# A change to a kernel

A Trainium2 kernel in raw Bass. Each change is traced through the code before it is run; then its result is given, and at the end why.

## The inputs

From the reference program:

~~~python
D_MODEL = 1024
BATCH = 1
SEQ = 512
DEPTH = 2
GRID_W = 64
CTX_LEN = 256
N_EVEN = (DEPTH + 1) // 2
N_ODD = DEPTH // 2
EPS = 1e-6
ML_HEADS = 4
ML_DK = 64
ML_DV = 128
ML_CHUNK = 64
SC_WIDTH = D_MODEL // 2
CONV_K = 3
HYB_SIZES = (ML_HEADS * ML_DK, ML_HEADS * ML_DK, ML_HEADS * ML_DV, ML_HEADS * ML_DV, 4 * ML_HEADS, SC_WIDTH, SC_WIDTH, SC_WIDTH)
HYB_IN = sum(HYB_SIZES)
HYB_OUT = ML_HEADS * ML_DV + SC_WIDTH
ATT_HEADS = 16
KV_HEADS = 4
HEAD_DIM = 64
ATT_IN = (ATT_HEADS + 2 * KV_HEADS) * HEAD_DIM
Q_BLOCK = 128
ROPE_THETA = 10000.0
MLP_HIDDEN = 4 * D_MODEL
DEPTH_2 = 1
CHUNK = 64
N_MEM = 256
SB_HEADS = 8
SB_HEAD_DIM = 64
SB_WIDTH = SB_HEADS * SB_HEAD_DIM
SB_BLOCK = 128
CONV_CH = 256
CONV_WIDTH = 31
SSM_CH = 256
SSM_GROUP = 16
SSM_GROUPS = SSM_CH // SSM_GROUP
SSM_STATE = 64
MIX_WIDTH = SB_WIDTH + CONV_CH + SSM_CH
IN_PROJ = 3 * SB_WIDTH + 2 * CONV_CH + SSM_CH
XA_HEADS = 4
XA_HEAD_DIM = D_MODEL // XA_HEADS
XA_WIDTH = XA_HEADS * XA_HEAD_DIM
def setup_inputs(seed=0):
    out = dict(first_inputs(seed))
    for name, value in second_inputs(seed + 1).items():
        if name != "x":
            out[name + "_2"] = value
    return out
def setup_inputs(seed=0):
    import zlib
    import numpy as np
    out = dict(_drawn_inputs(seed))
    spreads = {}
    factors = {'mlstm_norm_g': 6.261,
     'q_norm_g': 8.0,
     'k_norm_g': 8.0,
     'norm_mix_g_2': 6.666,
     'sb_q_norm_g_2': 8.0,
     'sb_k_norm_g_2': 8.0,
     'conv_dw_b_2': 7.826,
     'conv_ln_g_2': 8.0,
     'conv_ln_b_2': 8.0,
     'ssm_lam_re_2': 8.0,
     'ssm_lam_im_2': 3.111,
     'ssm_log_dt_2': 4.075,
     'ssm_b_re_2': 4.426,
     'ssm_b_im_2': 4.128,
     'ssm_c_re_2': 4.698,
     'ssm_c_im_2': 4.089,
     'branch_norm_g_2': 7.237,
     'norm_xa_g_2': 8.0,
     'norm_mem_g_2': 8.0,
     'xa_q_norm_g_2': 8.0,
     'xa_k_norm_g_2': 8.0,
     'norm_ffn_g_2': 8.0}
    for name, (base, spread) in spreads.items():
        noise = np.random.default_rng([zlib.crc32(name.encode()), seed]).standard_normal(out[name].shape)
        drawn = base * np.exp(spread * noise) if base else spread * noise
        out[name] = __import__('jax').numpy.asarray(drawn.astype(out[name].dtype))
    for name, factor in factors.items():
        out[name] = (out[name] * factor).astype(out[name].dtype)
    return out
~~~

## The kernel

This version passes the check below. Parts that the changes do not touch are left out, as marked.

~~~python
from contextlib import ExitStack
import numpy as np
import concourse.bass as bass
from concourse import mybir
F32 = mybir.dt.float32
F32R = mybir.dt.float32r
ALU = mybir.AluOpType
ACT = mybir.ActivationFunctionType
AX = mybir.AxisListType
P = 128
D = 1024
KC = D // P
NCTX = 256
NX = 512
NT = NCTX + NX
EPS = 1e-6
# ... lines 17 to 21 left out
ATT_HEADS, KV_HEADS, HEAD_DIM = 16, 4, 64
# ... lines 23 to 25 left out
RING = 4
# ... lines 27 to 30 left out
ADA_CHUNKS = 48
ADA_FIRST = 16
ADA_PE = 8
C_ONE, C_ID, C_ROT, C_BLK, C_MF, C_MB, C_TRI, C_NEG, C_MS = range(9)
N_CONST = 9
def column_numbers(spec):
    at, numbers = 0, {}
    for name, n in spec:
        numbers[name] = at
        at += n
    numbers["total"] = at
    return numbers
PC = column_numbers([("ada_b", 96), ("n1g", 16), ("n2g", 16), ("conv_w", 12), ("mn_g", 4), ("gate_b", 4),
# ... lines 44 to 49 stand in the diff
    p += [("q0", "A")] * 2 + [("k0", "A")] * 2 + [("v0", "W")] * 4 + [("o0", "A")] * 4
    p += [("gc0", "A"), ("u0", "V"), ("gb0", "A")] * 4 + [("gate0", "V")]
# ... lines 52 to 61 left out
PLAN = _plan()
def first(kind, nth=0):
    at = [i for i, (k, _) in enumerate(PLAN) if k == kind]
    return at[nth]
T_OUT1 = first("out1")
# ... lines 67 to 69 left out
def block_program(nc, wstream, adastream, xin, mem, cvec, pcols, consts, ropes, ssm_b, ssm_c, small, out):
    stack = ExitStack()
    with stack:
        sems = {}
        def S(name):
            if name not in sems:
                sems[name] = stack.enter_context(nc.semaphore(name))
            return sems[name]
        base = nc.sbuf_base + (-nc.sbuf_base) % 64
        at = [base]
        def sb(name, shape, dt=F32, offset=None):
            size = 4 * int(np.prod(shape[1:]))
            if offset is None:
                offset = at[0]
                at[0] += size + (-size) % 32
            assert offset + size <= nc.sbuf_usable_end, (name, offset, size)
            return nc.alloc_sbuf_tensor_at(name, shape, dt, offset=offset)
        X = sb("X", [P, KC, NT])
        ha_at = at[0]
        HA = sb("HA", [P, 4, 2, NT], F32R)
        hb_at = at[0]
        HB = sb("HB", [P, 4, 2, NT], F32R)
        RAW = sb("RAW", [P, RAW_RING, TILE])
# ... lines 93 to 98 stand in the diff
        MOD = sb("MOD", [P, 2, ADA_CHUNKS, 2])
        MODQ = sb("MODQ", [P, 24])
        CV = sb("CV", [P, KC, 2])
        CVE = sb("CVE", [P, KC, 2])
        AT = sb("AT", [P, KC, 2])
        AS = sb("AS", [P, 6, 2, ML_HEADS])
        prm_at = at[0]
        at[0] += 24 * KC * 4
        ZERO = sb("ZERO", [P, 2])
        EPSC = sb("EPSC", [P, 2])
        LNC = sb("LNC", [P, 2])
        arena = at[0]
# ... lines 111 to 121 left out
        PS = nc.alloc_psum_tensor("PS", [P, 8, 512], F32)
        def const(i, rows=P, cols=P):
            return CST[0:rows, i, 0:cols]
        def pc(col, n=1, rows=P):
            return PCT[0:rows, col:col + n]
        def H(k):
            return (HA if k < 4 else HB)[:, k % 4]
# ... lines 129 to 139 left out
        for _, who in PLAN:
# ... lines 141 to 151 left out
        MB = sb("MB", [P, 2, 2, 512], offset=hb_at)
        EM = sb("EM", [P, 2, 2, 512], offset=hb_at + 8192)
        DT = sb("DT", [P, 4, 512], offset=hb_at + 16384)
# ... lines 155 to 157 left out
        NUM = sb("NUM", [P, 2, 512], offset=arena + 67840)
        CS = sb("CS", [P, 2, NX], offset=ada_at)
# ... lines 160 to 181 stand in the diff
        HSPLIT += [(QH[:, c, :], QL[:, c, :]) for c in range(8)]
        ROPED = [sum(x[4] for x in HJOBS[:j]) for j in range(len(HJOBS) + 1)]
        SLOTS = 11
        SMALL = sb("SMALL", [P, 1536], offset=ada_at)
        PRM = sb("PRM", [P, 24, KC], offset=prm_at)
        KM = sb("KM", [P, KC, NCTX], offset=arena)
# ... lines 188 to 198 left out
        CH = sb("CH", [P, 2, NX + 32], offset=arena + 49152)
# ... lines 200 to 227 left out
        def prm(i, c=None):
            return PRM[:, i, :] if c is None else PRM[:, i, c:c + 1]
# ... lines 230 to 260 left out
        UNITS = [unit_steps(u) for u in range(2 * ML_HEADS)]
# ... lines 262 to 264 left out
        for u in range(len(UNITS)):
            more = u + 1 < len(UNITS)
# ... lines 267 to 275 left out
        def _(sp):
            def load(dst, src, name):
                sp.dma_start(dst, src).then_inc(S(name), 16)
            def ada(i, q=0, stride=0):
                if not isinstance(q, int) or i >= ADA_FIRST + ADA_RING:
                    sp.wait_ge(S("ada_done"), 2 * stride * q + 2 * (i - ADA_PE - ADA_RING + 1))
                load(ADA[:, i % ADA_RING, :], adastream[q * stride + i], f"ada_in{i % ADA_RING}")
            def weights(t, q=0):
                if t >= RAW_RING or not isinstance(q, int):
                    sp.wait_ge(S("w_lo"), q * 16 + t - RAW_RING + 1)
# ... lines 286 to 309 left out
            sp.wait_ge(S("ada_done"), 2 * (2 * ADA_CHUNKS - ADA_PE))
            load(CS[:, :, :], ropes, "ropes_in")
            def stretch(t, end):
                if (end - t) // 16 > 0:
                    with sp.Fori(0, (end - t) // 16) as q:
                        for j in range(16):
                            weights(t + j, q)
# ... lines 317 to 327 stand in the diff
            load(X[:, :, 0:NCTX], ssm_b, "b_in")
            stretch(T_U2 + 8, T_OUT2 + RING)
            sp.wait_ge(S("tile_done"), T_OUT2)
            load(CC[:, :, :, :], ssm_c, "c2_in")
            stretch(T_OUT2 + RING, LAST_TILE)
            for m in range(KC):
                sp.wait_ge(S("x_new"), of_norm("2c", "x_new", m + 1))
                sp.dma_start(out[:, m, :], X[:, m, NCTX:NT]).then_inc(S("out_done"), 16)
            sp.wait_ge(S("out_done"), 16 * KC)
        @block.gpsimd
        def _(pool):
            def low(t, q=0):
                pool.wait_ge(S("w_hi"), q * 4 + t + 1)
                pool.tensor_tensor(HL[:, t % RING, 1, :], RAW[:, t % RAW_RING, :],
                                   HL[:, t % RING, 0, :].bitcast(F32), ALU.subtract).then_inc(S("w_lo"), 1)
# ... lines 343 to 348 left out
                for j in range(t, end):
                    low(j)
# ... lines 351 to 358 stand in the diff
                linked[0] += 1
                ins.then_inc(S("pool_link"), 1)
# ... lines 361 to 367 stand in the diff
            pool.tensor_copy(prm(R_W7C), prm(R_COS))
            link(pool.tensor_copy(prm(R_W7S), prm(R_SIN)))
            wide = 1
            while wide < P:
                wc = prm(R_W7C).unsqueeze(2).to_broadcast([P, KC, wide])
                ws = prm(R_W7S).unsqueeze(2).to_broadcast([P, KC, wide])
# ... lines 374 to 391 left out
            for c in range(KC):
# ... lines 393 to 405 left out
                tt(im, im, PTM[:, :], ALU.subtract).then_inc(S("turned"), 1)
# ... lines 407 to 409 left out
        def _(pe):
# ... lines 411 to 445 left out
            def gemm_pair(t, regions, src, q=0, nk=KC, ready=None):
                pe.wait_ge(S("w_lo"), q * per["T"] + t + 2)
                banks_free(t, q)
                banks_free(t + 1, q)
                for k in range(nk):
                    ready(k)
                    a = src(k)
                    for tt in (t, t + 1):
                        for wp, ap in ((0, 0), (0, 1), (1, 0)):
                            for r in regions:
                                lo, hi = REG[r]
                                mm = pe.matmul(bank(tt % 2, r), HL[:, tt % RING, wp, k * P:(k + 1) * P], a[:, ap, lo:hi],
                                               start=(k == 0 and (wp, ap) == (0, 0)),
                                               stop=(k == nk - 1 and (wp, ap) == (1, 0)))
                        if k == nk - 1:
                            mm.then_inc(S("tile_done"), 1)
# ... lines 462 to 485 left out
            def norm_ready(n):
                def ready(k):
# ... lines 488 to 491 left out
            def mlp(layer, t0, regions):
                nid = f"{layer}b"
                def quarter(q):
# ... lines 495 to 497 left out
                    for j in range(8):
                        def ready(k):
# ... lines 500 to 505 left out
            def mlstm():
# ... lines 507 to 541 left out
                for u, steps in enumerate(UNITS):
# ... lines 543 to 546 left out
                    for i, (b, d, lo, hi, _) in enumerate(steps):
# ... lines 548 to 557 left out
                        pe.matmul(den, const(C_ONE), w, start=opens, stop=ends).then_inc(S("summed"), 1)
                        if u % 2 and d == 1 and b + 2 < 6:
                            scores(u, b + 2)
                        for at_, what in ((0, 0), (1, 1), (4, "sum"), (8, 2), (9, 3)):
                            if in_unit(u, at_) != i:
# ... lines 563 to 565 left out
                                    square_sum(u - 1)
                            elif u + 1 < len(UNITS):
# ... lines 568 to 574 stand in the diff
                                   CV[:, k, v:v + 1].to_broadcast([P, P]), const(C_ID), start=True, stop=True)
            mm.then_inc(S("c_rows"), 1)
# ... lines 577 to 579 left out
            ready = norm_ready("0a")
# ... lines 581 to 592 left out
            ready = None
            gemm_pair(t, "cx", H, ready=lambda k: pe.wait_ge(S("mix0_lo"), 2 * (k + 1) if k < 4 else 5 + k))
# ... lines 595 to 611 left out
            def head_rotate(j):
# ... lines 613 to 617 left out
                pe.matmul(PS[:, 6, :], const(C_ROT), HJOBS[j][2], start=True, stop=True).then_inc(S("hn_rot"), 1)
            for i in range(1, SLOTS + 2):
                if i < SLOTS:
                    gemm(t, "cx" if i < 3 else "x", H)
                    t += 1
                for j, job in enumerate(HJOBS):
                    if job[0] == i - 1:
                        head_sum(j)
                for j, job in enumerate(HJOBS):
# ... lines 627 to 690 stand in the diff
            mlp(1, t, "x")
            t += 64
            def head_sums(hd, j):
                name = hd.name
                slot, parts, n, m, _ = hd.jobs[j]
# ... lines 696 to 704 left out
            ready = norm_ready("2a")
# ... lines 706 to 772 left out
            def stick(h):
# ... lines 774 to 778 left out
                for i in (3, 2, 1, 0):
# ... lines 780 to 783 left out
                    pe.matmul(PS[:, i, lo:lo + P], const(C_ID), const(C_MS), start=False, stop=True,
                              skip_group_check=True).then_inc(S("sb_logits"), 1)
# ... lines 786 to 789 left out
                for i in (3, 2, 1, 0):
                    pe.wait_ge(S("sb_softplus"), 4 * h + 4 - i)
                    for j in range(i, 4):
                        mm = pe.matmul(PS[:, i, j * P:NX], const(C_TRI if j == i else C_NEG),
                                       SPB[:, SB_OFF[j]:SB_OFF[j] + NX - j * P], start=False, stop=True,
                                       skip_group_check=True)
# ... lines 796 to 798 left out
                for i in (3, 2, 1, 0):
                    pe.wait_ge(S("sb_weights"), 4 * h + 4 - i)
                    mm = pe.matmul(PS[p, 6, i * P:NX], VS[:, i, h * 64:h * 64 + 64],
                                   AB[:, h % 2, SB_OFF[i]:SB_OFF[i] + NX - i * P], start=(i == 3), stop=(i == 0),
                                   skip_group_check=True)
# ... lines 804 to 882 left out
            def group(t, q, n, before):
# ... lines 884 to 886 left out
                for j in range(8):
                    def ready(k):
# ... lines 889 to 896 left out
        def _(act):
            def high(t, q=0):
# ... lines 899 to 922 left out
            def norm(n, regions, bias):
                act.activation(LNC[:, 0:1], EPSC[:, 0:1], ACT.Ln).then_inc(S("ln_table"), 1)
# ... lines 925 to 931 left out
                act.activation(RS[:, lo:hi], RS[:, lo:hi], ACT.Exp, scale=-0.5).then_inc(S("norm_rsqrt"), 1)
# ... lines 933 to 969 left out
            act.activation(prm(R_DT), pc(PC["ldt"], KC), ACT.Exp).then_inc(S("prm_act"), 1)
            act.wait_ge(S("prm_dve"), 1)
            act.activation(prm(R_MAG), prm(R_T0), ACT.Exp).then_inc(S("prm_act"), 1)
# ... lines 973 to 979 stand in the diff
                square("0a", k, 0, NT, f"x_in{k // 2}", 32)
            act.wait_ge(S("c_rows"), 1)
            act.activation(CB[:, :, :], PS[:, 0:4, :].rearrange("p (v b) n -> p v (b n)", v=2),
                           ACT.Copy).then_inc(S("c_rows_read"), 1)
            for t in range(AHEAD):
                high(t)
# ... lines 986 to 1008 left out
            act.activation(SCR[:, :, :], SCR[:, :, :], ACT.Exp, scale=-1.0).then_inc(S("gate_exp"), 1)
            act.wait_ge(S("gate_exp"), 1)
            act.activation(SCR[:, :, :], SCR[:, :, :], ACT.Ln, bias=1.0).then_inc(S("gate_exp"), 1)
            def broadcast(u, i):
# ... lines 1013 to 1016 left out
                dst = (MB if i < 2 else EM)[:, u % 2, i % 2, 0:n]
# ... lines 1018 to 1031 left out
            def rsqrt_h(u):
# ... lines 1033 to 1036 left out
                act.activation(E2[:, 0:n], E2[:, 0:n], ACT.Exp, scale=-0.5).then_inc(S("h_rsqrt"), 1)
            def high_h(u):
                lo, hi = REG["cx"[u % 2]]
                act.wait_ge(S("h_out"), u + 1)
# ... lines 1041 to 1047 stand in the diff
                for i, (b, d, lo, hi, diag) in enumerate(steps):
                    n = STEP0[u] + i
# ... lines 1050 to 1083 left out
            for i in range(4):
                act.activation(HB[:, i, 0, :], CO[:, i, :], ACT.Copy).then_inc(S("conv_hi"), 1)
# ... lines 1086 to 1097 left out
            def head_rsqrt(j):
# ... lines 1099 to 1104 left out
                act.activation(HR[:, j % 2, 0:hi - lo], HR[:, j % 2, 0:hi - lo], ACT.Exp,
                               scale=-0.5).then_inc(S("hn_rsqrt"), 1)
            for i in range(1, SLOTS + 3):
                if i < SLOTS:
                    tile(t)
                    for j, (slot, r, dst, g, _) in enumerate(HJOBS):
                        if slot != i:
                            continue
                        src = bank(t % 2, r)
# ... lines 1114 to 1121 left out
                for j, job in enumerate(HJOBS):
                    if job[0] == i - 1:
                        head_rsqrt(j)
                for j, job in enumerate(HJOBS):
# ... lines 1126 to 1150 stand in the diff
                t += 1
            norm("1b", "x", shift((1, 3)))
            act.wait_ge(S("norm_hi"), of_norm("1b", "hi", KC))
            for k in range(KC):
                square("2m", k, 0, NCTX, "mem_in", 16)
# ... lines 1156 to 1158 left out
            def head_evac(hd, t, s, reg="x"):
                j = max(i for i in range(len(hd.jobs)) if hd.first_square[i] <= s)
                _, parts, n, _, _ = hd.jobs[j]
                dst, g = parts[s - hd.first_square[j]]
# ... lines 1163 to 1170 left out
            def heads_rsqrt(hd, j):
                _, _, n, _, dim = hd.jobs[j]
# ... lines 1173 to 1177 left out
                act.activation(hd.hr[:, j % 2, 0:n], hd.hr[:, j % 2, 0:n], ACT.Exp,
                               scale=-0.5).then_inc(S(hd.name + "_rsqrt"), 1)
            norm("2a", "cx", lambda k, c: None)
            for i in range(2):
                tile(t)
                act.activation(UU[:, i, :], bank(t % 2, "x"), ACT.Copy).then_inc(S("free_A"), 1)
                t += 1
            for i in range(2):
                tile(t)
# ... lines 1187 to 1193 stand in the diff
                    head_evac(HEADS2, t, s, "x" if i < 8 else "c")
                    s += 1
                    t += 1
                elif i < SLOTS2:
                    for _ in range(4):
                        tile(t)
                        t += 1
                for j, job in enumerate(HEADS2.jobs):
# ... lines 1202 to 1208 left out
                if i == 16:
# ... lines 1210 to 1212 left out
                    act.activation(HT2[:, 1, :], HT2[:, 1, :], ACT.Exp, scale=-0.5).then_inc(S("cv_rsqrt"), 1)
# ... lines 1214 to 1222 left out
            for g in range(4):
                act.wait_ge(S("bt_done"), g + 1)
                act.activation(BT[:, g // 2, 4 * (g % 2):4 * (g % 2) + 4, :],
                               PS[:, 4 + g % 2, :].rearrange("p (c n) -> p c n", n=P), ACT.Copy).then_inc(S("bt_ready"), 1)
# ... lines 1227 to 1234 left out
            for h in range(SB_HEADS):
# ... lines 1236 to 1246 left out
                act.activation(ab, ab, ACT.Exp, scale=-1.0).then_inc(S("sb_ln"), 1)
                act.wait_ge(S("sb_ln"), 2 * h + 1)
                act.activation(ab, ab, ACT.Ln, bias=1.0).then_inc(S("sb_ln"), 1)
                for i in (3, 2, 1, 0):
                    act.wait_ge(S("sb_args"), 4 * h + 4 - i)
                    act.activation(ab[:, SB_OFF[i]:SB_OFF[i] + NX - i * P], PS[:, i, i * P:NX],
                                   ACT.Exp).then_inc(S("sb_weights"), 1)
# ... lines 1254 to 1279 left out
            for k in range(8):
# ... lines 1281 to 1285 left out
                act.activation(H(m)[:, 0, NCTX:NT], TA[:, k % 2, :], ACT.Copy,
                               scale=pc(PC["brg"] + m)).then_inc(S("mix_hi"), 1)
# ... lines 1288 to 1349 left out
        def _(dve):
# ... lines 1351 to 1414 left out
            def mlp(layer, t0, regions, next_norm):
                lo, hi = span(regions)
                free0 = freed_by["V"][t0]
                def quarter(q):
                    def low(j):
                        dve.wait_ge(S(f"hid_v{layer}"), q * 8 + j + 1)
                        dve.wait_ge(S(f"hid_hi{layer}"), q * 8 + j + 1)
                        dve.tensor_tensor(HID[:, j, 1, lo:hi], T2[:, j % 2, lo:hi],
                                          HID[:, j, 0, lo:hi].bitcast(F32), ALU.subtract).then_inc(S(f"hid_ready{layer}"), 1)
# ... lines 1424 to 1430 left out
                    for m in range(8):
# ... lines 1432 to 1438 left out
                        if layer == 0 and m == 7:
                            dve.wait_ge(S("ada_done"), q * 24 + 2 * (60 - ADA_PE))
                            columns = MOD[:, 1, :, :].rearrange("p n c -> p (n c)")
                            dst = columns[:, 24 * q:24 * q + 24] if isinstance(q, int) else columns[:, bass.ds(q * 24, 24)]
                            dve.tensor_copy(dst, MODQ[:, :]).then_inc(S("mod_copied"), 1)
# ... lines 1444 to 1453 left out
            def ada(i, q=0, stride=0):
# ... lines 1455 to 1461 left out
                for v in range(2):
                    col = 2 * i + v
                    dst = columns[:, col:col + 1] if i < ADA_CHUNKS else MODQ[:, col - 2 * ADA_CHUNKS:col - 2 * ADA_CHUNKS + 1]
# ... lines 1465 to 1467 left out
                    dve.tensor_tensor_reduce(ADJ[:, :], tile, CB[:, v, :], 1.0, 0.0, ALU.mult, ALU.add,
                                             dst).then_inc(S("ada_done"), 1)
            def modulation(layer, lo, hi):
                n = hi - lo
                b = pc(PC["ada_b"] + layer * ADA_CHUNKS + lo, n).unsqueeze(2).to_broadcast([P, n, 2])
                src = MOD[:, layer, lo:hi, :]
                if (layer, lo) == (0, 0):
                    dve.wait_ge(S("ada_pe_done"), ADA_PE)
                    src = PS[:, 4, 0:2 * n].rearrange("p (n c) -> p n c", c=2)
                else:
                    dve.wait_ge(S("ada_done"), 2 * (layer * ADA_CHUNKS + hi - ADA_PE))
                link(dve.tensor_tensor(MOD[:, layer, lo:hi, :], src, b, ALU.add))
            def gains(layer, mod, col):
                g = pc(col, KC).unsqueeze(2).to_broadcast([P, KC, 2])
# ... lines 1482 to 1488 stand in the diff
            def ts(out, a, x, y, op0, op1):
                return dve.tensor_scalar(out, a, x, y, op0, op1)
            def tt(out, a, b, op):
                return dve.tensor_tensor(out, a, b, op)
            tt(prm(R_T0), lr, prm(R_DT), ALU.mult).then_inc(S("prm_dve"), 1)
            ts(PCT[:, PC["qs8"]:PC["qs8"] + 1], pc(PC["sbqg"]), 0.125, None, ALU.mult, ALU.bypass)
            link(tt(prm(R_TH), li, prm(R_DT), ALU.mult))
# ... lines 1496 to 1499 left out
            src = prm(R_TH)
            for x in part:
                link(dve.scalar_tensor_tensor(prm(R_T1), prm(R_T3), -float(x), src, ALU.mult, ALU.add))
                src = prm(R_T1)
# ... lines 1504 to 1510 left out
            tt(prm(R_T0), lr, lr, ALU.mult)
            link(tt(prm(R_T3), li, li, ALU.mult))
            link(tt(prm(R_T0), prm(R_T0), prm(R_T3), ALU.add))
            dve.reciprocal(prm(R_T0), prm(R_T0))
            tt(prm(R_FR), prm(R_AR), lr, ALU.mult)
            tt(prm(R_FI), prm(R_AI), lr, ALU.mult)
            tt(prm(R_T2), prm(R_AI), li, ALU.mult)
            link(tt(prm(R_T3), prm(R_AR), li, ALU.mult))
# ... lines 1519 to 1530 stand in the diff
            dve.wait_ge(S("c_rows_read"), 1)
            for i in range(ADA_PE, ADA_FIRST):
# ... lines 1533 to 1587 left out
            def scan(dst, src, op, d):
# ... lines 1589 to 1593 left out
                for sl, n in parts:
                    other = ZERO[0:4, 0:1].to_broadcast([4, n]) if op == ALU.add else src[:, sl]
                    link(dve.tensor_tensor_scan(dst[:, sl], src[:, sl], other, start, op, op))
                    start = dst[:, 0:1]
            for d in range(2):
                scan(SCR[:, d], G[:, 2 * d + 1], ALU.add, d)
            dve.tensor_tensor(G[:, 0:4:2, :], G[:, 0:4:2, :], SCR[:, :, :], ALU.subtract).then_inc(S("gate_rows"), 1)
            dve.wait_ge(S("gate_rows"), 1)
            for d in range(2):
                scan(G[:, 2 * d + 1], G[:, 2 * d], ALU.max, d)
# ... lines 1604 to 1611 stand in the diff
                dve.wait_ge(S("summed"), STEP0[u + 1])
                if u:
# ... lines 1614 to 1648 left out
            def low_h(u):
                lo, hi = REG["cx"[u % 2]]
                dve.wait_ge(S("h_hi"), u + 1)
                dve.tensor_tensor(HA[:, u // 2, 1, lo:hi], E1[:, 0:hi - lo], HA[:, u // 2, 0, lo:hi].bitcast(F32),
                                  ALU.subtract).then_inc(S("mix0_lo"), 1)
            def mask(n):
# ... lines 1655 to 1663 left out
                dve.tensor_tensor(MD[:, i % 2, :], MB[:, u % 2, d, diag - j0:diag - j0 + P],
                                  const(C_MF if d == 0 else C_MB), ALU.add).then_inc(S("diag"), 1)
# ... lines 1666 to 1693 left out
            for i in range(4):
                dve.wait_ge(S("conv_hi"), i + 1)
                dve.tensor_tensor(HB[:, i, 1, :], CO[:, i, :], HB[:, i, 0, :].bitcast(F32),
                                  ALU.subtract).then_inc(S("mix0_lo"), 1)
# ... lines 1698 to 1715 left out
            def head_scale(j):
                _, r, dst, _, _ = HJOBS[j]
# ... lines 1718 to 1720 left out
                refined(dst, dst, HR[:, j % 2, 0:n], HEAD_DIM).then_inc(S("hn_scaled"), 1)
            def head_rope(j):
                _, r, dst, _, rope = HJOBS[j]
# ... lines 1724 to 1729 left out
                dve.tensor_tensor(dst, dst, HT[:, 1, :], ALU.add).then_inc(S("hn_roped"), 1)
                dve.wait_ge(S("hn_roped"), ROPED[j] + 1)
            def head_low(j):
                dve.wait_ge(S("hn_high"), j + 1)
                hi, lo = HSPLIT[j]
                dve.tensor_tensor(lo, HJOBS[j][2], hi.bitcast(F32), ALU.subtract).then_inc(S("hn_low"), 1)
# ... lines 1736 to 1743 left out
                    head_low(i - 4)
            va, vl = (v[:, :, :].rearrange("p b (k d) -> p b k d", d=64) for v in (VA, VL))
# ... lines 1746 to 1752 stand in the diff
                src = PS[:, 2 * (u % 2):2 * (u % 2) + 2, :].rearrange("p b n -> p (b n)")[:, 0:NT]
# ... lines 1754 to 1788 stand in the diff
            for k in range(KC):
                acc_square("2m", k, 0, NCTX)
# ... lines 1791 to 1795 left out
            def heads_scale(hd, j):
                _, parts, n, _, dim = hd.jobs[j]
# ... lines 1798 to 1832 left out
            def taps(n):
                for k in range(tap[0], min(tap[0] + n, CONV_W)):
                    for c in range(2):
                        w = pc(PC["dww"] + c * CONV_W + k)
                        src = CH[:, c, k:k + NX]
# ... lines 1838 to 2077 left out
    at = 0
# ... lines 2079 to 2099 left out
    for at, name in ((PC["qg"], "q_norm_g"), (PC["kg"], "k_norm_g"), (PC["sbqg"], "sb_q_norm_g_2"), (PC["sbkg"], "sb_k_norm_g_2")):
        put(at, np.concatenate([x[name][0]] * 2)[:, None])
    for at, name in ((PC["mixg"], "norm_mix_g_2"), (PC["dwb"], "conv_dw_b_2"), (PC["lng"], "conv_ln_g_2"),
                     (PC["lnb"], "conv_ln_b_2"), (PC["brg"], "branch_norm_g_2"), (PC["xag"], "norm_xa_g_2"),
                     (PC["memg"], "norm_mem_g_2"), (PC["xqg"], "xa_q_norm_g_2"), (PC["xkg"], "xa_k_norm_g_2"),
                     (PC["ffng"], "norm_ffn_g_2"), (PC["lamr"], "ssm_lam_re_2"), (PC["lami"], "ssm_lam_im_2"),
                     (PC["ssd"], "ssm_d_2")):
# ... lines 2107 to 2177 left out
~~~

## The check

Each version is built for the chip and then run in the instruction-level simulator with its race detector on. The run must end, and the outputs must be finite and agree with the reference within bounds. A version can fail by a data race, a semaphore race, a deadlock, NaN or inf, wrong values, a read of memory that it has not written, or a refusal by the build. The simulator fills memory that was never written with NaN and refuses most reads of bytes that still belong to an earlier tile.

## Change 1, to the kernel above

~~~diff
--- before.py
+++ after.py
@@ -44,6 +44,7 @@
            ("qg", 1), ("kg", 1), ("mixg", 8), ("sbqg", 1), ("sbkg", 1), ("dww", 62), ("dwb", 2),
            ("lng", 2), ("lnb", 2), ("brg", 8), ("xag", 8), ("memg", 8), ("xqg", 2), ("xkg", 2),
            ("ffng", 8), ("qs8", 1), ("lamr", 8), ("lami", 8), ("ldt", 8), ("ssd", 2)])
+ONCE = {n: i + 1 for i, n in enumerate(("eps_set", "prm_ready", "c_silu", "a_cols", "v_split", "att_fixed"))}
 PLAN = []
 def _plan():
     p = []
@@ -93,6 +94,7 @@
         HL = sb("HL", [P, RING, 2, TILE], F32R)
         ada_at = at[0]
         ADA = sb("ADA", [P, ADA_RING, TILE])
+        cb_at = at[0]
         CB = sb("CB", [P, 2, D])
         CST = sb("CST", [P, N_CONST, P])
         PCT = sb("PCT", [P, PC["total"]])
@@ -160,22 +162,37 @@
         QH = sb("QH", [P, KC, NX], F32R, offset=arena)
         QL = sb("QL", [P, KC, NX], F32R, offset=arena + 16384)
         QA = sb("QA", [P, KC, NX], offset=arena + 16384)
-        KH = sb("KH", [P, 2, NT], F32R, offset=arena + 32768)
-        KL = sb("KL", [P, 2, NT], F32R, offset=arena + 38912)
-        KA = sb("KA", [P, 2, NT], offset=arena + 38912)
+        KHL = sb("KHL", [P, KV_HEADS, NT], F32R, offset=arena + 32768)
+        KH = sb("KH", [P, 2, NT], F32R, offset=arena + 63488)
+        KL = sb("KL", [P, 2, NT], F32R, offset=cb_at)
+        KA = sb("KA", [P, 2, NT], offset=cb_at)
         VH = sb("VH", [P, 6, KV_HEADS, P], F32R, offset=arena + 45056)
         VL = sb("VL", [P, 6, 256], F32R, offset=arena + 57344)
         VA = sb("VA", [P, 6, 256], offset=arena + 57344)
         HSQ = sb("HSQ", [P, 2, NX], offset=arena + 45056)
         HR = sb("HR", [P, 2, NX], offset=arena + 49152)
         HT = sb("HT", [P, 2, NX], offset=arena + 53248)
-        PH = sb("PH", [P, 2, NX], F32R, offset=ada_at)
-        PL = sb("PL", [P, 2, NX], F32R, offset=ada_at + 4096)
-        PA = sb("PA", [P, 2, NX], offset=ada_at + 4096)
-        RC = sb("RC", [P, NX], offset=arena + 63488)
-        RD = sb("RD", [64, NX], offset=arena + 65536)
-        MR = sb("MR", [P, NX], F32R, offset=arena + 65536)
-        SM = sb("SM", [P, ATT_HEADS * 4], offset=arena + 67584)
+        PH01 = sb("PH01", [P, 2, 2, 256], F32R, offset=ada_at)
+        PL01 = sb("PL01", [P, 2, 2, 256], F32R, offset=ada_at + 4096)
+        PA01 = sb("PA01", [P, 2, 2, 256], offset=ada_at + 4096)
+        PH2 = sb("PH2", [P, 2, NT], F32R, offset=hb_at + 12288)
+        PL2 = sb("PL2", [P, 2, NT], F32R, offset=hb_at + 18432)
+        PA2 = sb("PA2", [P, 2, NT], offset=hb_at + 18432)
+        PROBS = [(PH01[:, i], PL01[:, i], PA01[:, i]) for i in range(2)]
+        PROBS += [(PH2[:, :, 0:256], PL2[:, :, 0:256], PA2[:, :, 0:256])]
+        QB = sb("QB", [P, 3, NX], F32R, offset=arena + 63488)
+        QC = sb("QC", [P, 3, NX], F32R, offset=cb_at)
+        RC = sb("RC", [P, NX], offset=cb_at + 6144)
+        RD = sb("RD", [64, NX], offset=arena + 69632)
+        SM = sb("SM", [P, ATT_HEADS * 4], F32R, offset=arena + 71680)
+        IDR = sb("IDR", [P, P], F32R, offset=arena + 71936)
+        def key_row(kv, kb):
+            s = 3 * kv + kb // 2
+            return H(s // 2)[:, s % 2, kb % 2 * P:(kb % 2 + 1) * P]
+        def kv_of(n):
+            return 2 * (n // 8) + n % 2
+        def halves(x):
+            return x.rearrange("p (a b) -> p a b", a=2)
         HJOBS = [(1 + c, r, KA[:, c, REG[r][0]:REG[r][1]], PC["kg"], r == "x") for c in range(2) for r in "xc"]
         HJOBS += [(3 + c, "x", QA[:, c, :], PC["qg"], True) for c in range(8)]
         HSPLIT = [(KH[:, c, REG[r][0]:REG[r][1]], KL[:, c, REG[r][0]:REG[r][1]]) for c in range(2) for r in "xc"]
@@ -317,11 +334,30 @@
                     t += (end - t) // 16 * 16
                 for j in range(t, end):
                     weights(j)
-            stretch(t, 116)
+            stretch(t, T_OUT1 + RING + 1)
             sp.wait_ge(S("norm_scaled"), of_norm("1a", "scaled", KC))
             load(X[:, :, 0:NCTX], mem, "mem_in")
-            stretch(116, T_OUT1 + 8)
-            sp.wait_ge(S("att_low"), ATT_HEADS)
+            def move(dst, src, name):
+                sp.dma_start(dst.bitcast(F32), src.bitcast(F32)).then_inc(S(name), 16)
+            sp.wait_ge(S("hn_low"), 4)
+            for kv in range(KV_HEADS):
+                p, c = slice(64 * (kv % 2), 64 * (kv % 2) + 64), kv // 2
+                move(KHL[0:64, kv, :], KH[p, c, :], "k_in")
+                move(KHL[64:P, kv, :], KL[p, c, :], "k_in")
+                for i in range(3):
+                    s = 3 * kv + i
+                    move(H(s // 2)[0:64, s % 2, 0:256], KH[p, c, 256 * i:256 * i + 256], "k_in")
+            sp.wait_ge(S("k_in"), 16 * 5 * KV_HEADS)
+            for n in range(ATT_HEADS):
+                p, c = slice(64 * (n % 2), 64 * (n % 2) + 64), n // 2
+                sp.wait_ge(S("hn_low"), 4 + c + 1)
+                if n >= 3:
+                    sp.wait_ge(S("att_scores"), 6 * (n - 2))
+                move(QB[0:64, n % 3, :], QH[p, c, :], f"q_in{n % 3}")
+                move(QB[64:P, n % 3, :], QH[p, c, :], f"q_in{n % 3}")
+                move(QC[0:64, n % 3, :], QL[p, c, :], f"q_in{n % 3}")
+            stretch(T_OUT1 + RING + 1, T_OUT1 + 8)
+            sp.wait_ge(S("att_low"), ATT_HEADS // 2)
             load(SMALL[:, :], small, "small_in")
             stretch(T_OUT1 + 8, T_U2 + 8)
             sp.wait_ge(S("norm_scaled"), of_norm("2a", "scaled", KC))
@@ -351,8 +387,8 @@
             lows(0, T_OUT1 + AHEAD)
             for g in range(6 * ATT_HEADS):
                 pool.wait_ge(S("att_ph"), g + 1)
-                pool.tensor_tensor(PL[:, g % 2, :], PA[:, g % 2, :], PH[:, g % 2, :].bitcast(F32),
-                                   ALU.subtract).then_inc(S("att_prob"), 1)
+                high, rest, full = PROBS[g % 3]
+                pool.tensor_tensor(rest, full, high.bitcast(F32), ALU.subtract).then_inc(S("att_prob"), 1)
             lows(T_OUT1 + AHEAD, T_OUT2 + AHEAD)
             linked = [0]
             def link(ins):
@@ -361,7 +397,7 @@
                 pool.wait_ge(S("pool_link"), linked[0])
             def tt(out, a, b, op):
                 return pool.tensor_tensor(out, a, b, op)
-            pool.wait_ge(S("prm_ready"), 1)
+            pool.wait_ge(S("dve_once"), ONCE["prm_ready"])
             pool.wait_ge(S("tile_done"), T_OUT2)
             pool.memset(TC[:, :, 0:1], 1.0)
             pool.memset(TS_[:, :, 0:1], 0.0)
@@ -568,7 +604,7 @@
                                 broadcast(u + 1, what)
                 square_sum(len(UNITS) - 1)
             pe.wait_ge(S("params_in"), 32)
-            pe.wait_ge(S("c_silu"), 1)
+            pe.wait_ge(S("dve_once"), ONCE["c_silu"])
             for v in range(2):
                 for k in range(KC):
                     mm = pe.matmul(PS[:, 2 * v + k // 4, k % 4 * P:(k % 4 + 1) * P],
@@ -627,64 +663,67 @@
                     if job[0] == i - 2:
                         head_rotate(j)
             pe.wait_ge(S("hn_low"), len(HJOBS))
-            pe.wait_ge(S("v_split"), 1)
+            pe.wait_ge(S("dve_once"), ONCE["v_split"])
+            pe.wait_ge(S("k_in"), 16 * 5 * KV_HEADS)
+            pe.wait_ge(S("dve_once"), ONCE["att_fixed"])
             def att_rows(n, b):
-                u, c, p = 4 * n + b, n // 2, slice(64 * (n % 2), 64 * (n % 2) + 64)
+                u = 4 * n + b
+                if b == 0:
+                    pe.wait_ge(S(f"q_in{n % 3}"), 48 * (n // 3 + 1))
                 if u >= 2:
                     pe.wait_ge(S("att_max"), u - 1)
                 for bk, lo, hi in ((0, 0, 512), (1, 512, NT)):
-                    mm = pe.matmul(PS[:, 2 * (u % 2) + bk, 0:hi - lo], QH[p, c, b * P:(b + 1) * P],
-                                   KH[p, c // 4, lo:hi], start=True, stop=True)
+                    mm = pe.matmul(PS[:, 2 * (u % 2) + bk, 0:hi - lo], QB[:, n % 3, b * P:(b + 1) * P],
+                                   KHL[:, kv_of(n), lo:hi], start=True, stop=True)
                 mm.then_inc(S("att_rows"), 1)
             def att_turn(n):
                 pe.wait_ge(S("att_max"), 4 * n + 4)
-                if n >= 2:
-                    pe.wait_ge(S("att_out"), n - 1)
                 for b in range(4):
-                    mm = pe.matmul(PS[0:1, 6 + n % 2, b * P:(b + 1) * P], SM[:, 4 * n + b:4 * n + b + 1],
-                                   const(C_ID), start=True, stop=True)
+                    at_ = 256 + b % 2 * P
+                    mm = pe.matmul(PS[0:1, 1 + 2 * (b // 2), at_:at_ + P], SM[:, 4 * n + b:4 * n + b + 1],
+                                   IDR[:, :], start=True, stop=True)
                 mm.then_inc(S("att_turn"), 1)
             def att_scores(n, kb):
-                g, c, p = 6 * n + kb, n // 2, slice(64 * (n % 2), 64 * (n % 2) + 64)
+                g, kv = 6 * n + kb, kv_of(n)
                 if g >= 2:
                     pe.wait_ge(S("att_exp"), g - 1)
-                keys = slice(kb * P, (kb + 1) * P)
                 dst = PS[:, 4 + g % 2, :]
-                pe.matmul(dst, KH[p, c // 4, keys], QH[p, c, :], start=True, stop=False)
-                pe.matmul(dst, KH[p, c // 4, keys], QL[p, c, :], start=False, stop=False)
-                pe.matmul(dst, KL[p, c // 4, keys], QH[p, c, :], start=False, stop=False)
+                pe.matmul(dst, KHL[:, kv, kb * P:(kb + 1) * P], QB[:, n % 3, :], start=True, stop=False)
                 if kb == 0:
                     pe.wait_ge(S("att_shift"), n + 1)
-                ones = VH[64:65, 0, 0, 64:65].to_broadcast([1, P])
-                pe.matmul(dst, ones, MR[64:65, :], start=False, stop=True).then_inc(S("att_scores"), 1)
-            def att_values(n, kb):
-                g, j = 6 * n + kb, n % 2
-                kv = 2 * (n // 8) + j
+                pe.matmul(dst, key_row(kv, kb), QC[:, n % 3, :], start=False, stop=True).then_inc(S("att_scores"), 1)
+            def att_values(g):
+                n, kb = g // 6, g % 6
+                kv = kv_of(n)
+                high, rest, _ = PROBS[g % 3]
+                if kb == 0 and n >= 2:
+                    pe.wait_ge(S("att_out"), n - 1)
+                dst = halves(PS[:, 6 + n % 2, :])
+                pe.wait_ge(S("att_ph"), g + 1)
+                pe.matmul(dst, VH[:, kb, kv, :], high, start=(kb == 0), stop=False)
+                pe.matmul(halves(PS[0:64, 6 + n % 2, :]), VL[:, kb, 64 * kv:64 * kv + 64], high,
+                          start=False, stop=(kb == 5), skip_group_check=True)
                 pe.wait_ge(S("att_prob"), g + 1)
-                dst = PS[:, 6 + n % 2, :]
-                pe.matmul(dst, VH[:, kb, kv, :], PH[:, g % 2, :], start=(kb == 0), stop=False)
-                pe.matmul(PS[0:64, 6 + n % 2, :], VL[:, kb, 64 * kv:64 * kv + 64], PH[:, g % 2, :],
-                          start=False, stop=(kb == 5), skip_group_check=True)
-                pe.matmul(dst, VH[:, kb, kv, :], PL[:, g % 2, :], start=False,
-                          stop=(kb == 5)).then_inc(S("att_values"), 1)
+                pe.matmul(dst, VH[:, kb, kv, :], rest, start=False, stop=(kb == 5)).then_inc(S("att_values"), 1)
             for b in range(4):
                 att_rows(0, b)
             att_turn(0)
-            for n in range(ATT_HEADS):
-                for kb in range(6):
-                    att_scores(n, kb)
-                    if kb >= 2:
-                        att_values(n, kb - 2)
-                    elif n:
-                        att_values(n - 1, kb + 4)
-                    if n + 1 < ATT_HEADS:
-                        if kb < 4:
-                            att_rows(n + 1, kb)
-                        elif kb == 4:
-                            att_turn(n + 1)
-            att_values(ATT_HEADS - 1, 4)
-            att_values(ATT_HEADS - 1, 5)
-            gemm_pair(t, "x", H, ready=lambda k: pe.wait_ge(S("att_low"), 2 * k + 2))
+            for b in range(2):
+                att_rows(1, b)
+            for g in range(6 * ATT_HEADS):
+                n, kb = g // 6, g % 6
+                att_scores(n, kb)
+                if g >= 3:
+                    att_values(g - 3)
+                if kb < 2 and n + 1 < ATT_HEADS:
+                    att_rows(n + 1, kb + 2)
+                if kb == 2 and n + 1 < ATT_HEADS:
+                    att_turn(n + 1)
+                if kb >= 4 and n + 2 < ATT_HEADS:
+                    att_rows(n + 2, kb - 4)
+            for g in range(6 * ATT_HEADS - 3, 6 * ATT_HEADS):
+                att_values(g)
+            gemm_pair(t, "x", H, ready=lambda k: pe.wait_ge(S("att_low"), k + 1))
             for j in range(2, 8):
                 gemm(t + j, "x", H)
             t += 8
@@ -973,7 +1012,7 @@
             act.wait_ge(S("prm_dve"), 2)
             act.activation(prm(R_SIN), prm(R_T1), ACT.Sin)
             act.activation(prm(R_T2), prm(R_T1), ACT.Sin, scale=0.5).then_inc(S("prm_act"), 1)
-            act.wait_ge(S("eps_set"), 1)
+            act.wait_ge(S("dve_once"), ONCE["eps_set"])
             act.wait_ge(S("c_in"), 16)
             act.activation(CVE[:, :, :], CV[:, :, :], ACT.Exp, scale=-1.0).then_inc(S("c_exp"), 1)
             for k in range(KC):
@@ -1041,7 +1080,7 @@
                 act.activation(HA[:, u // 2, 0, lo:hi], E1[:, 0:hi - lo], ACT.Copy).then_inc(S("h_hi"), 1)
             for i in range(4):
                 broadcast(0, i)
-            act.wait_ge(S("a_cols"), 1)
+            act.wait_ge(S("dve_once"), ONCE["a_cols"])
             for u, steps in enumerate(UNITS):
                 j0, j1 = REG["cx"[u % 2]]
                 act.wait_ge(S("bank7_read"), USE7["bc", u, 3] + 1)
@@ -1126,25 +1165,23 @@
                     if job[0] == i - 3:
                         act.wait_ge(S("hn_ready"), j + 1)
                         act.activation(HSPLIT[j][0], job[2], ACT.Copy).then_inc(S("hn_high"), 1)
-            def att_exp(n, kb):
-                g = 6 * n + kb
+            def att_exp(g):
+                high, _, full = PROBS[g % 3]
                 act.wait_ge(S("att_scores"), g + 1)
-                if g >= 2:
-                    act.wait_ge(S("att_values"), g - 1)
-                act.activation(PA[:, g % 2, :], PS[:, 4 + g % 2, :], ACT.Exp,
-                               scale=HEAD_DIM ** -0.5).then_inc(S("att_exp"), 1)
+                if g >= 3:
+                    act.wait_ge(S("att_values"), g - 2)
+                act.activation(full, halves(PS[:, 4 + g % 2, :]), ACT.Exp, scale=HEAD_DIM ** -0.5).then_inc(S("att_exp"), 1)
                 act.wait_ge(S("att_exp"), g + 1)
-                act.activation(PH[:, g % 2, :], PA[:, g % 2, :], ACT.Copy).then_inc(S("att_ph"), 1)
-            def att_high(n):
-                c, p = n // 2, slice(64 * (n % 2), 64 * (n % 2) + 64)
-                act.wait_ge(S("att_out"), n + 1)
-                act.activation(H(c)[p, 0, NCTX:NT], RC[p, :], ACT.Copy).then_inc(S("att_high"), 1)
-            for n in range(ATT_HEADS):
-                for kb in range(6):
-                    att_exp(n, kb)
-                    if kb == 4 and n:
-                        att_high(n - 1)
-            att_high(ATT_HEADS - 1)
+                act.activation(high, full, ACT.Copy).then_inc(S("att_ph"), 1)
+            def att_high(c):
+                act.wait_ge(S("att_out"), 2 * c + 2)
+                act.activation(H(c)[:, 0, NCTX:NT], RC[:, :], ACT.Copy).then_inc(S("att_high"), 1)
+            for g in range(6 * ATT_HEADS):
+                att_exp(g)
+                n = g // 6
+                if g % 6 == 0 and n >= 3 and n % 2:
+                    att_high((n - 3) // 2)
+            att_high(ATT_HEADS // 2 - 1)
             for i in range(8):
                 tile(t)
                 square("1b", i, NCTX, NT, "x_new", of_norm("1a", "x_new", i + 1))
@@ -1187,7 +1224,7 @@
                 act.activation(HT2[:, i, :], bank(t % 2, "x"), ACT.Exp, scale=-1.0).then_inc(S("free_A"), 1)
                 tile(t + 1)
                 t += 2
-            act.wait_ge(S("prm_ready"), 1)
+            act.wait_ge(S("dve_once"), ONCE["prm_ready"])
             s = 0
             for i in range(SLOTS2 + 1):
                 if i < 8 or 9 <= i < 17:
@@ -1482,7 +1519,7 @@
                 link(dve.scalar_tensor_tensor(AT[:, :, :], MOD[:, layer, mod * KC:(mod + 1) * KC, :], 1.0, g,
                                               ALU.add, ALU.mult))
             dve.memset(ZERO[:, :], 0.0)
-            dve.memset(EPSC[:, :], EPS).then_inc(S("eps_set"), 1)
+            dve.memset(EPSC[:, :], EPS).then_inc(S("dve_once"), 1)
             dve.wait_ge(S("params_in"), 32)
             dve.wait_ge(S("prm_act"), 1)
             lr, li = pc(PC["lamr"], KC), pc(PC["lami"], KC)
@@ -1519,12 +1556,12 @@
             tt(prm(R_FR), prm(R_FR), prm(R_T2), ALU.add)
             link(tt(prm(R_FI), prm(R_FI), prm(R_T3), ALU.subtract))
             tt(prm(R_FR), prm(R_FR), prm(R_T0), ALU.mult)
-            tt(prm(R_FI), prm(R_FI), prm(R_T0), ALU.mult).then_inc(S("prm_ready"), 1)
-            dve.wait_ge(S("prm_ready"), 1)
+            tt(prm(R_FI), prm(R_FI), prm(R_T0), ALU.mult).then_inc(S("dve_once"), 1)
+            dve.wait_ge(S("dve_once"), ONCE["prm_ready"])
             dve.wait_ge(S("c_exp"), 1)
             link(dve.tensor_scalar(CVE[:, :, :], CVE[:, :, :], 1.0, None, ALU.add))
             link(dve.reciprocal(CVE[:, :, :], CVE[:, :, :]))
-            dve.tensor_tensor(CV[:, :, :], CV[:, :, :], CVE[:, :, :], ALU.mult).then_inc(S("c_silu"), 1)
+            dve.tensor_tensor(CV[:, :, :], CV[:, :, :], CVE[:, :, :], ALU.mult).then_inc(S("dve_once"), 1)
             for k in range(KC):
                 acc_square("0a", k, 0, NT)
             dve.wait_ge(S("params_in"), 32)
@@ -1604,8 +1641,8 @@
             dve.tensor_tensor(SCR[:, :, :], SCR[:, :, :], G[:, 1:4:2, :], ALU.add).then_inc(S("gate_rows"), 1)
             dve.wait_ge(S("bank7_written"), 1)
             dve.tensor_copy(AS[:, :, :, :].rearrange("p b d h -> p d b h"),
-                            PS[:, 7, 0:48].rearrange("p (d b h) -> p d b h", d=2, b=6)).then_inc(S("a_cols"), 1)
-            dve.wait_ge(S("a_cols"), 1)
+                            PS[:, 7, 0:48].rearrange("p (d b h) -> p d b h", d=2, b=6)).then_inc(S("dve_once"), 1)
+            dve.wait_ge(S("dve_once"), ONCE["a_cols"])
             dve.sem_inc(S("bank7_read"), 1)
             def denominators(u):
                 n = REG["cx"[u % 2]][1] - REG["cx"[u % 2]][0]
@@ -1746,7 +1783,15 @@
             dve.tensor_copy(VH[:, :, :, 64:P],
                             const(C_ONE)[:, 0:64].unsqueeze(1).unsqueeze(1).to_broadcast([P, 6, KV_HEADS, 64]))
             link(dve.tensor_copy(VH[:, :, :, 0:64], va))
-            dve.tensor_tensor(vl, va, VH[:, :, :, 0:64].bitcast(F32), ALU.subtract).then_inc(S("v_split"), 1)
+            dve.tensor_tensor(vl, va, VH[:, :, :, 0:64].bitcast(F32), ALU.subtract).then_inc(S("dve_once"), 1)
+            dve.tensor_copy(IDR[:, :], const(C_ID))
+            marks = const(C_ID)[64:P, 64:65].unsqueeze(1).to_broadcast([64, 2, 256])
+            for k in range(6):
+                dve.tensor_copy(H(k)[64:P, :, 0:256], marks)
+            dve.wait_ge(S("k_in"), 16 * 5 * KV_HEADS)
+            dve.tensor_copy(QC[64:P, :, :], const(C_ID)[64:P, 0:1].unsqueeze(1).to_broadcast([64, 3, NX])).then_inc(
+                S("dve_once"), 1)
+            dve.wait_ge(S("dve_once"), ONCE["att_fixed"])
             def att_max(n, b):
                 u = 4 * n + b
                 dve.wait_ge(S("att_rows"), u + 1)
@@ -1754,35 +1799,39 @@
                 dve.reduce_max(SM[:, u:u + 1], src, AX.X).then_inc(S("att_max"), 1)
             def att_shift(n):
                 dve.wait_ge(S("att_turn"), n + 1)
-                if n:
-                    dve.wait_ge(S("att_scores"), 6 * n)
-                dve.tensor_scalar(MR[64:65, :], PS[0:1, 6 + n % 2, :], -1.0, None, ALU.mult).then_inc(S("att_shift"), 1)
+                if n >= 3:
+                    dve.wait_ge(S("att_scores"), 6 * (n - 2))
+                dve.tensor_scalar(halves(QC[64:65, n % 3, :]), PS[0:1, 1:4:2, 256:512], -1.0, None,
+                                  ALU.mult).then_inc(S("att_shift"), 1)
             def att_out(n):
                 p = slice(64 * (n % 2), 64 * (n % 2) + 64)
                 dve.wait_ge(S("att_values"), 6 * n + 6)
                 link(dve.reciprocal(RD[:, :], PS[64:P, 6 + n % 2, :]))
                 dve.tensor_tensor(RC[p, :], PS[0:64, 6 + n % 2, :], RD[:, :], ALU.mult).then_inc(S("att_out"), 1)
-            def att_low(n):
-                c, p = n // 2, slice(64 * (n % 2), 64 * (n % 2) + 64)
-                dve.wait_ge(S("att_high"), n + 1)
-                dve.tensor_tensor(H(c)[p, 1, NCTX:NT], RC[p, :], H(c)[p, 0, NCTX:NT].bitcast(F32),
+            def att_low(c):
+                dve.wait_ge(S("att_high"), c + 1)
+                dve.tensor_tensor(H(c)[:, 1, NCTX:NT], RC[:, :], H(c)[:, 0, NCTX:NT].bitcast(F32),
                                   ALU.subtract).then_inc(S("att_low"), 1)
+                dve.wait_ge(S("att_low"), c + 1)
             for b in range(4):
                 att_max(0, b)
             att_shift(0)
+            for b in range(2):
+                att_max(1, b)
             for n in range(ATT_HEADS):
-                more = n + 1 < ATT_HEADS
-                for kb in range(6):
-                    if kb < 4 and more:
-                        att_max(n + 1, kb)
-                    if kb == 1 and n:
-                        att_out(n - 1)
-                    if kb == 4 and n:
-                        att_low(n - 1)
-                if more:
+                if n + 1 < ATT_HEADS:
+                    att_max(n + 1, 2)
+                    att_max(n + 1, 3)
                     att_shift(n + 1)
+                if n >= 3 and n % 2:
+                    att_low((n - 3) // 2)
+                if n:
+                    att_out(n - 1)
+                if n + 2 < ATT_HEADS:
+                    att_max(n + 2, 0)
+                    att_max(n + 2, 1)
             att_out(ATT_HEADS - 1)
-            att_low(ATT_HEADS - 1)
+            att_low(ATT_HEADS // 2 - 1)
             residual_tiles(t + 10, "x", (1, 2), "1a", "1b")
             gains(1, 4, PC["n2g"] + KC)
             norm("1b", "x")
~~~

### Trace

1. Hunks in order:
- `ONCE` numbers six DVE milestones 1..6 on one semaphore, `dve_once`.
- `cb_at` names the CB bytes.
- Attention buffers are re-laid: KHL, KH/QB, KL/KA/QC, RC in CB; PH01/PL01 in ADA; PH2/PL2 in HB; RD, SM, IDR at the arena end.
- SP gets 20 `k_in` moves and 48 moves on `q_in0..2`, and a shorter weights stretch.
- Pool uses `PROBS[g % 3]`; the waits become `dve_once`.
- PE gets new rows, turn, scores and values; turn moves from banks 6/7 to banks 1/3, columns 256:512.
- ACT: exp runs three deep, high goes per pair.
- DVE: milestones, IDR/marks/QC fill, shift reading banks 1/3, low per pair.

2. Bytes. KHL is 4*768*4 = 12288, arena+32768..45056, where VH starts. VH ends at 57344, VL at 63488. KH and QB are 6144 each, 63488..69632. RD ends at 71680, SM at 71936, IDR at 72448. NUM already ended at 67840+4096 = 71936, so growth is at most 512 bytes. RAW_RING, ADA_RING and other tensors are left out, so no total forms. CB holds 8192: QC 6144 plus RC 2048 fits exactly. PH2 at hb_at+12288 is H(6), PL2 at +18432 is H(7), and `[:, :, 0:256]` keeps to the context columns.

3. `dve_once`. The DVE text gives EPSC (1), R_FI (2), CV (3), AS (4), `vl` (5), QC fill (6), matching `ONCE`. All increments come from one strict-FIFO engine. Closed.

4. Who writes the operands? KHL rows 0:64 are KH and rows 64:128 are KL; QB holds QH twice, so one product gives KH·QH + KL·QH. `key_row` rows 0:64 are KH; rows 64:128 are `marks`, identity column 64, which is 1 on partition 64 only. QC rows 0:64 are QL, rows 64:128 are zero from identity column 0, then row 64 is minus the maximum. The second product gives KH·QL - max. Three key slots per kv reach s = 11, H(5)[.,1], and `for k in range(6)` marks them all. The algebra holds.

5. Does QB destroy KH, or QC destroy KL, before the moves have read them? SP waits `k_in` >= 16*5*4 = 320 = 20 DMAs before the first QB/QC move, and DVE waits the same before filling QC. Only full counts are waited on, as the Trainium skill's DMA page requires. Closed. The H context columns: the moves wait `hn_low` >= 4, which follows slot 2, the last "cx" gemm printed; later slots read "x", columns 256:768. The V projection lines are left out.

6. Ring of three. Trip n = 3: SP waits `att_scores` >= 6, so head 0 has finished with QB[0] and QC[0]; `att_shift(3)` also waits 6. PE waits `q_in0` >= 96. Trip n = 15: both wait 78, head 12 finished. Row 64 and rows 0:64 are disjoint. For probabilities, `att_exp(g)` waits `att_values` >= g-2, so value g-3 is complete before slot g%3 is rewritten. Closed.

7. Can the queues deadlock? At n = 3 DVE runs max(4,2), max(4,3), shift(4), low(0), out(2). Low(0) needs `att_high` 1, issued by ACT after exp(18), and that needs scores 19, which need shift(3) from DVE trip 2. PE values(24), at g = 27, waits `att_out` >= 3; out(2) needs values >= 18, reached at g = 20. No cycle. The last high waits `att_out` 16 and the last low waits high 8. SP's stretch to T_OUT1+RING+1 depends on RAW_RING and AHEAD, left out.

8. RC: out(0) and out(1) fill the halves in trips 1 and 2, high(0) reads them, and low(0) precedes out(2) in trip 3. Low's completion is waited for, so RC is not overwritten early.

9. Does turn, in its new place, share a bank with rows? Turn writes `PS[0:1, 1 + 2 * (b // 2), at_:at_ + P]`: bank 1 for b = 0,1 and bank 3 for b = 2,3, columns 256..511. DVE then reads `PS[0:1, 1:4:2, 256:512]`. The shape [1,2,256] matches `halves(QC[64:65, n%3, :])`. Rows write bank 2*(u%2) whole and bank 2*(u%2)+1, columns 0:256. The bytes are disjoint, but banks 1 and 3 and quadrant 0 are shared.

10. First trip. PE issues `att_turn(0)`, then `att_rows(1, 0)` with u = 4. Its waits are `q_in1` >= 48 and `att_max` >= 3; turn(0) already needed `att_max` >= 4, so that one is met. The product into bank 1 follows the one into bank 0. Rows(1,1), u = 5, waits `att_max` >= 4, also met, and writes banks 2 and 3. Meanwhile DVE waits `att_turn` >= 1 and starts its 512-element read of banks 1 and 3. Neither rows call waits `att_shift`; the first such wait is in `att_scores(0, 0)`, after both.

11. Middle trip, n = 5. Turn(6) is issued at kb = 2. Rows(7,0) at kb = 4 has u = 28 and waits `att_max` >= 27; rows(7,1) waits 28. Both were reached for turn(6). Could something else order shift(6) first? Scores(5,3) and (5,4) wait only `att_exp`. Values(30), at kb = 3, wait `att_out` >= 4, which is out(3), in DVE trip 4, before shift(6) in trip 5. Q moves for head 7 wait `att_scores` >= 30. Pool waits only `att_ph`. The first PE wait on `att_shift` >= 7 is scores(6,0), after rows(7,1). Nothing closes it. Last trips: n = 13 issues rows(15,0) and (15,1) with shift(14) unordered in the same way; at n = 14 and 15 no `n + 2` rows exist.

12. Is that harmful when the columns differ? The Trainium skill's PSUM page says a TensorE write and a VectorE access to one bank x 32-partition quadrant at once raise PSUM_COLLISION, disjoint columns included, and that reads can return wrong data; guarding must be by bank. Rows write partitions 0..127 and the shift reads partition 0: the same quadrant. The old code put turn in bank 6+n%2, and later values there followed scores that waited for `att_shift`, so it had this order.

13. Remaining places. Turn's `start=True` clears only written bits, and each row product is a single start/stop, so no sum is lost. Turn(n+1) against the read by shift(n): scores(n,0) waited `att_shift` >= n+1. The value banks: `att_out` >= n-1 guards bank 6+n%2. `att_low` >= k+1 matches eight pairs, and SMALL waits 8. Turn's operands, SM and IDR, are both F32R and IDR is written before `att_fixed`.

14. Weighing. Data flow, rings and counts hold. The one access without order is DVE's shift read of banks 1 and 3 against the next rows' writes into them, met first right after `att_turn(0)`, where both are ready together. The bytes are disjoint, so it fails only as a bank conflict; the remaining doubt is whether the checker judges by bank. The forecast is a data race of the PSUM bank kind.

Verdict before the run: it fails with a data race (chance of passing: 40 in 100).

### Result

The version failed with a data race.

~~~text
PsumBankConflict: PSUM bank conflict (core 0): DVE READ(PS) and the earlier PE WRITE(PS) both use PSUM bank 1, partitions 0-31, and nothing orders them: the earlier instruction is PE instruction #5374 and engine DVE is only synchronized with PE instructions through #5372.
Prior Instruction I-5143 :  PE Matmult out=[dt.float32@PS_set+512:[[4096, 128], [1, 256]]] in=[dt.float32r@KHL_94_set+1280:[[3072, 128], [1, 256]], dt.float32r@QB_110_set+512:[[1536, 128], [1, 128]]] start_tensor_calc=True stop_tensor_calc=True tile_size=(128, 128) tile_position=(0, 0)  update:S[att_rows]++1
Current Instruction I-15591 : DVE TensorScalarPtr wait:S[att_turn]>=1 out=[dt.float32r@QC_111_set+98304:[[1536, 1], [1, 512]]] in=[dt.float32@PS_set+768:[[4096, 1], [1024, 2], [1, 256]], -1] op0=AluOpType.mult reverse0=False op1=AluOpType.bypass reverse1=False apply_transpose=False is_tensor_scalar_addr=False is_scalar_tensor_tensor=False is_tensor_tensor_scan=False negate_second_output=False  update:S[att_shift]++1
~~~

## Trying a fix

Step 10 found this. PE Matmult I-5143 is the bank 1 half of `att_rows(1, 0)` (u = 4); DVE I-15591 is `att_shift(0)`, holding `att_turn` >= 1. The repair must order each shift before the next rows, so rows wait at b = 0.

~~~diff
--- before.py
+++ after.py
@@ -671,4 +671,6 @@
                 if b == 0:
                     pe.wait_ge(S(f"q_in{n % 3}"), 48 * (n // 3 + 1))
+                    if n:
+                        pe.wait_ge(S("att_shift"), n)
                 if u >= 2:
                     pe.wait_ge(S("att_max"), u - 1)
~~~

Rows (n, 0) wait for `att_shift` >= n, so shift(n-1) has left banks 1 and 3; rows (n, 1) follow in queue order. The new risk is a cycle: at kb = 4 of trip n, shift(n+1) needs turn(n+1), issued at kb = 2, and `att_scores` 6 * (n - 1), already issued; no cycle shows. The remaining doubt is later code that the stopped run had not reached. Chance of passing: 84 in 100.

The patched version failed with a data race.

~~~text
RaceCondition: Single-core race (core 0)
WRITE(RD_113) without proper synchronization with prior op READ(RD_113) which is DVE instruction #1154, but this WRITE is only synchronized with DVE instructions through #1153.
Prior Instruction I-15850 : DVE TensorTensor wait:S[dve_link]>=173 out=[dt.float32@RC_112_set:[[512, 64], [1, 512]]] in=[dt.float32@PS_set+3072:[[4096, 64], [1, 512]], dt.float32@RD_113_set:[[512, 64], [1, 512]]] op=AluOpType.mult  update:S[att_out]++1
Current Instruction I-15852 : DVE Reciprocal wait:S[att_values]>=96 out=[dt.float32@RD_113_set:[[512, 64], [1, 512]]] in=[dt.float32@PS_set+265728:[[4096, 64], [1, 512]]]  update:S[dve_link]++1
~~~

### A second try, on top of the first

The bank conflict is gone: the run now reaches `att_out(15)`, and a fault that it hid shows. I-15850 is the multiply of `att_out(14)` reading RD; I-15852 is the reciprocal of `att_out(15)`, waiting `att_values` >= 96 and overwriting RD. At the end of the loop nothing in trip 15 follows `att_out(14)`, since no `n + 2` exists, and `att_low(7)` comes after `att_out(15)`. Values of head 15 wait only `att_out` >= 14, so 96 does not cover the fifteenth increment. Earlier calls are ordered through a later `att_shift`, or, for heads 13 and 14, through `att_low(6)`. The change brought this by making low per pair. A repair must supply completion of multiply n - 1 before reciprocal n; the wait goes inside `att_out`, covering every call.

~~~diff
--- before.py
+++ after.py
@@ -1809,4 +1809,6 @@
                 p = slice(64 * (n % 2), 64 * (n % 2) + 64)
                 dve.wait_ge(S("att_values"), 6 * n + 6)
+                if n:
+                    dve.wait_ge(S("att_out"), n)
                 link(dve.reciprocal(RD[:, :], PS[64:P, 6 + n % 2, :]))
                 dve.tensor_tensor(RC[p, :], PS[0:64, 6 + n % 2, :], RD[:, :], ALU.mult).then_inc(S("att_out"), 1)
~~~

Before `att_out(n)` the Vector queue has issued exactly n multiplies that raise `att_out`, so the wait is always met and names the last reader of RD. It cannot deadlock, and the next increment comes after it. RC needs no more: its halves differ within a pair, and `att_low` waits for itself. What remains is the reuse of CB, ADA and the arena by left-out later lines, plus the values. Chance of passing: 83 in 100.

The patched version passed the check.

The run confirms both waits together; the patched version was not run on a chip. Both cure by order. `att_rows(n, 0)` for n >= 1 gives up its overlap with `att_shift(n - 1)`, also for its bank 0 product, which shares no bank with that read. In `att_out`, only the last call lacked order. The second wait meets the check's rule; no run shows that a chip would misread RD without it. The check reports no other fault.

## Why change 1 failed

The first rule, from the Trainium skill's PSUM page, is order per bank and 32-partition quadrant, not per byte. By that page a chip would be harmed when the two overlap: PSUM_COLLISION, and possibly wrong read data even at disjoint columns. The old turn lay outside the rows' banks.

The second rule: the check does not take Vector queue order as completion, so an overwrite of RD needs to be ordered after its last reader by a wait, direct or through other engines, or an explicit drain. `link` orders only the write before that read. Before the change, `att_low(n - 1)` stood before each `att_out(n)`, behind `att_high` and so `att_out`.

The trace in hindsight. The forecast was right, by the true cause. Steps 9 and 10 decided it. The message settles step 14's doubt whether the checker judges by bank.

Step 14 is too narrow in "The one access without order". The second run showed another: `att_out(14)` and `att_out(15)` back to back, with no wait for the first one's read of RD. Step 8 traced RC through these calls but not RD. Steps 2, 5 and 7 left sums or waits open on left-out lines; the patched version passed with those lines as they are.

To carry over. When a small PSUM result moves into free columns of banks that another stream reuses, check that the other stream's next write to that bank and quadrant is ordered after the result's reader, not only after its own former readers. When a step is made rarer, check which orders its waits supplied, above all in the last trips of the loop.
